# A change to a kernel

A Trainium2 kernel in Tile for eight cores. Each change is traced through the code before it is run; then its result is given, and at the end why.

## The inputs

From the reference program:

~~~python
D_MODEL = 1024
BATCH = 1
SEQ = 128
DEPTH = 1
DEC_BATCH = 1
DEC_SEQ = 2048
PAST_LEN = 128
GRID_W = 64
N_HEADS = 4
HEAD_DIM = 64
V_DIM = 2 * HEAD_DIM
QK_WIDTH = N_HEADS * 2 * HEAD_DIM
ATTN_WIDTH = N_HEADS * V_DIM
CONV_WIDTH = D_MODEL - ATTN_WIDTH
CONV_K = 3
IN_WIDTH = 2 * QK_WIDTH + ATTN_WIDTH + 3 * CONV_WIDTH
D_FF = -(-8 * D_MODEL // (3 * 256)) * 256
ROPE_THETA = 10000.0
Q_BLOCK = 128
EPS = 1e-6
ATTN_SCALE = HEAD_DIM ** -0.5
kernel_name = "hybrid_diffattn_shortconv_dit_step"
_drawn_inputs = setup_float32
def setup_float32(seed: int = 0) -> dict:
    key = jax.random.key(0)
    ks = jax.random.split(key, 24)
    f32 = jnp.float32
    nrm = lambda k, s, sc: jax.random.normal(k, s, f32) * sc
    gain = lambda k, s: 1.0 + 0.1 * jax.random.normal(k, s, f32)
    return {
        "x_prompt": nrm(ks[0], (BATCH, SEQ, D_MODEL), 1.0),
        "x_sample": nrm(ks[1], (DEC_BATCH, DEC_SEQ, D_MODEL), 1.0),
        "cache_k": nrm(ks[2], (DEC_BATCH, DEPTH, PAST_LEN, N_HEADS, 2 * HEAD_DIM), 1.0),
        "cache_v": nrm(ks[3], (DEC_BATCH, DEPTH, PAST_LEN, N_HEADS, V_DIM), 1.0),
        "c": nrm(ks[4], (DEC_BATCH, D_MODEL), 1.0),
        "c_ctx": nrm(ks[5], (D_MODEL,), 1.0),
        "w_ada": nrm(ks[6], (DEPTH, D_MODEL, 6 * D_MODEL), 0.5 * D_MODEL ** -0.5),
        "b_ada": nrm(ks[7], (DEPTH, 6 * D_MODEL), 0.02),
        "g_attn_pre": gain(ks[8], (DEPTH, D_MODEL)),
        "g_attn_post": gain(ks[9], (DEPTH, D_MODEL)),
        "g_ffn_pre": gain(ks[10], (DEPTH, D_MODEL)),
        "g_ffn_post": gain(ks[11], (DEPTH, D_MODEL)),
        "w_in": nrm(ks[12], (DEPTH, D_MODEL, IN_WIDTH), D_MODEL ** -0.5),
        "conv_w": nrm(ks[13], (DEPTH, CONV_K, CONV_WIDTH), CONV_K ** -0.5),
        "conv_b": nrm(ks[14], (DEPTH, CONV_WIDTH), 0.02),
        "lambda_q1": nrm(ks[15], (DEPTH, HEAD_DIM), 0.1),
        "lambda_k1": nrm(ks[16], (DEPTH, HEAD_DIM), 0.1),
        "lambda_q2": nrm(ks[17], (DEPTH, HEAD_DIM), 0.1),
        "lambda_k2": nrm(ks[18], (DEPTH, HEAD_DIM), 0.1),
        "g_subln": gain(ks[19], (DEPTH, V_DIM)),
        "w_out": nrm(ks[20], (DEPTH, D_MODEL, D_MODEL), D_MODEL ** -0.5),
        "w_ffn_in": nrm(ks[21], (DEPTH, D_MODEL, 2 * D_FF), D_MODEL ** -0.5),
        "w_ffn_out": nrm(ks[22], (DEPTH, D_FF, D_MODEL), D_FF ** -0.5),
    }
def setup_float32(seed=0):
    import zlib
    import numpy as np
    out = dict(_drawn_inputs(seed))
    spreads = {}
    factors = {'cache_k': 8.0,
     'cache_v': 8.0,
     'conv_b': 27.271,
     'lambda_q1': 7.626,
     'lambda_k1': 8.0,
     'lambda_q2': 8.0,
     'lambda_k2': 200.0,
     'g_subln': 3.471}
    for name, (base, spread) in spreads.items():
        noise = np.random.default_rng([zlib.crc32(name.encode()), seed]).standard_normal(out[name].shape)
        drawn = base * np.exp(spread * noise) if base else spread * noise
        out[name] = __import__('jax').numpy.asarray(drawn.astype(out[name].dtype))
    for name, factor in factors.items():
        out[name] = (out[name] * factor).astype(out[name].dtype)
    return out
def setup_inputs():
    return {k: jnp.asarray(v).astype(jnp.bfloat16) for k, v in setup_float32(0).items()}
~~~

## The kernel

This version passes the check below. Parts that the changes do not touch are left out, as marked.

~~~python
import math
from contextlib import ExitStack
import numpy as np
import ml_dtypes
import concourse.bass as bass
import concourse.tile as tile
from concourse import mybir
AF = mybir.ActivationFunctionType
OP = mybir.AluOpType
AX = mybir.AxisListType
BF = mybir.dt.bfloat16
F32 = mybir.dt.float32
EPS = 1e-6
GROUPS = [list(range(8))]
D = 1024
NH = 4
NQ = 276
L_MIN, L_MAX = 1e-20, 1e30
LAMBDA_INIT = 0.8 - 0.6 * math.exp(0.0)
def input_shard_spec():
    ax = ("core_a", "core_b", "hbm")
    return {
        "w_ada": (None, ax, None),
        "c": (None, ax),
        "c_ctx": (ax,),
    }
# ... lines 27 to 47 left out
def _consts():
    c = np.zeros((128, 384), np.float32)
    c[:, 0:128] = np.eye(128)
    for i in range(128):
        if i % 32 < 16:
            c[i + 16, 128 + i] = -1.0
        else:
            c[i - 16, 128 + i] = 1.0
    c[:, 256:384] = 1.0
    return c.astype(ml_dtypes.bfloat16)
def _consts32():
    c = np.zeros((128, 4), np.float32)
    for p in range(16):
        c[p, p % 2] = 1.0
    for p in range(128):
        c[p, 2] = 1.0 if (p // 16) % 2 == 0 else 0.0
        c[p, 3] = 0.0 if (p // 16) % 2 == 0 else -1.0
    return c
def kernel(tc, ins, outs):
    nc = tc.nc
    consts = (nc.inline_tensor(_tables(), "rot_tab"), nc.inline_tensor(_consts(), "cst_bf"), nc.inline_tensor(_consts32(), "cst_f32"))
    with tc.sbuf_pool(name="keep", bufs=1) as keep:
        flag = keep.tile([1, 1], mybir.dt.int32, name="flag")
        _layer(tc, ins, outs, consts, flag, False)
        bad = nc.values_load(flag[:], min_val=0, max_val=1)
        with tc.If(bad != 0, preferred_fallthrough_block=False):
            _layer(tc, ins, outs, consts, None, True)
def _layer(tc, ins, outs, consts, flag, safe):
    nc = tc.nc
    V, S, T, P = nc.vector, nc.scalar, nc.tensor, nc.gpsimd
    SP = P if safe else nc.sync
    ET = mybir.EngineType
    xs_d = ins["x_sample"][0]
    xp_d = ins["x_prompt"][0]
    w_in = ins["w_in"][0].rearrange("(k p) n -> p k n", p=128)
    w_out = ins["w_out"][0].rearrange("(k p) n -> p k n", p=128)
    w_f1 = ins["w_ffn_in"][0].rearrange("(k p) n -> p k n", p=128)
    w_f2 = ins["w_ffn_out"][0].rearrange("(k p) n -> p k n", p=128)
    tab_d, cst_d, c32_d = consts
    with ExitStack() as es:
        big = es.enter_context(tc.sbuf_pool(name="big", bufs=1))
        sm = es.enter_context(tc.sbuf_pool(name="sm", bufs=1))
        wk = es.enter_context(tc.sbuf_pool(name="wk", bufs=2))
        ps = es.enter_context(tc.psum_pool(name="ps", bufs=1))
        ms1 = ExitStack()
        ms1.enter_context(tc.manual_schedule())
        def bt(shape, dt, off, name):
            return big.tile(shape, dt, offset=off, name=name)
        def after(a, b):
            tc.add_manual_dep(a.ins, b.ins.name, mybir.DependencyInfo(mybir.DependencyClass.Sync, mybir.DependencyReason.DATA), reason="gate")
        def order(a, b):
            tc.add_manual_dep(a.ins, b.ins.name, mybir.DependencyInfo(mybir.DependencyClass.NoSync, mybir.DependencyReason.DATA), reason="order")
        def ps_s():
            return ps.tile([128, 2, 512], F32, name="S", tag="S", bufs=2)
        def ps_m():
            return ps.tile([128, 512], F32, name="mm", tag="mm", bufs=2)
        def bf8(pt):
            return pt[:].bitcast(BF).rearrange("p (k t) -> p k t", k=8)
        A0, B0, C0, D0, E0, F0 = 0, 24576, 49152, 83200, 128256, 173312
        class Region:
            def __init__(self, lo, hi):
                self.p, self.hi = lo, hi
            def tile(self, shape, dt, name):
                n = 4 if dt == F32 else 2
                for d in shape[1:]:
                    n *= d
                t = big.tile(shape, dt, offset=self.p, name=name)
                self.p += (n + 31) // 32 * 32
                assert self.p <= self.hi, (name, self.p, self.hi)
                return t
        RE = Region(E0 + 32768, E0 + 45056)
        RD = Region(D0 + 39232, E0)
        RA = Region(A0 + 16384, B0)
        RX = Region(A0 + 16384, B0)
# ... lines 122 to 127 left out
        V_all = bt([128, 8, 2, 4, 130], BF, C0 + 17408, "V_all")
        wada = bt([128, 6144], BF, D0, "wada")
        xs = bt([128, 2, 1024], BF, D0 + 12288, "xs")
        xh = bt([20, 1024], BF, D0 + 12288 + 4096, "xh")
# ... lines 132 to 136 left out
        t1s = [RF1.tile([128, 256], BF, f"t1_{i}") for i in range(2)]
        t2s = [RF1.tile([128, 256], BF, f"t2_{i}") for i in range(2)]
        kbs = [RF1.tile([128, 274], BF, f"kb_{i}") for i in range(2)]
        junkt = [RD.tile([128, 1024], BF, f"junk{i}") for i in range(2)]
        kmine = RE.tile([128, 4, 272], BF, "kmine")
        vmine = RE.tile([128, 2, 4, 130], BF, "vmine")
        vpm = RE.tile([16, 512], BF, "vpm")
        VP = RE.tile([128, 512], BF, "VP")
        par = RE.tile([128, 128], BF, "par")
        kcr = RE.tile([128, 4, 128], BF, "kcr")
        lamr = RE.tile([1, 4, 64], BF, "lamr")
        cst = sm.tile([128, 384], BF, name="cst")
        ident, perm, ones = cst[:, 0:128], cst[:, 128:256], cst[:, 256:384]
        c32 = sm.tile([128, 4], F32, name="c32")
        sel = sm.tile([16, 2], BF, name="sel")
        fmine = sm.tile([2, 64], BF, name="fmine")
        fall = sm.tile([16, 64], BF, name="fall")
        tab = bt([128, 514], BF, F0 + 7488, "tab")
        msk = sm.tile([128, 2], BF, name="msk")
        cond = sm.tile([128, 2], BF, name="cond")
        vc = sm.tile([128, 4, 130], BF, name="vc")
        uT = sm.tile([128, 8, NQ], BF, name="uT")
        xT = sm.tile([128, 8, 4, 68], BF, name="xT")
        catT = sm.tile([128, 8, 4, 68], BF, name="catT")
        qz = sm.tile([128, 4, 2, 2, 128], BF, name="qz")
        qpz = RE.tile([128, 4, 128], BF, "qpz")
        epsb = sm.tile([128, 1], F32, name="epsb")
        V.memset(epsb[:], EPS)
        warm = bt([128, 256], BF, F0 + 6400, "warm")
        V.memset(warm[:], 0.0)
        SP.dma_start(cond[:, 0:1], ins["c"][0].unsqueeze(1))
        SP.dma_start(cond[:, 1:2], ins["c_ctx"][:].unsqueeze(1))
        XQ = P if safe else S
        pid_x = XQ.partition_id()
        for a in range(2):
            SP.dma_start(wada[:, 1024 * a:1024 * a + 1024], ins["w_ada"][0, :, 1024 * a:1024 * a + 1024])
            XQ.dma_start(xs[:, a, :], xs_d[bass.ds(pid_x * 256 + 128 * a, 128), :])
        S.preload_act_table_set("natural_log_exp_and_others")
        pid_s = SP.partition_id()
        SP.dma_start(xh[2:18, :], xp_d[bass.ds(pid_s * 16, 16), :])
        SP.dma_start(xh[0:1, :], xs_d[bass.ds((pid_s * 256 + 2047) % 2048, 1), :])
        SP.dma_start(xh[1:2, :], xs_d[bass.ds((pid_s * 256 + 256) % 2048, 1), :])
        SP.dma_start(xh[18:19, :], xp_d[bass.ds((pid_s * 16 + 127) % 128, 1), :])
        SP.dma_start(xh[19:20, :], xp_d[bass.ds((pid_s * 16 + 16) % 128, 1), :])
        SP.dma_start(wkvq[:, :, 512:768], w_in[:, :, 512:768])
        P.dma_start(cst[:], cst_d[:])
        prow = {}
        rows = 0
        plist = []
        for nm, n in (("b_ada", 48), ("g_attn_pre", 8), ("g_attn_post", 8), ("g_ffn_pre", 8), ("g_ffn_post", 8),
                      ("conv_w", 12), ("conv_b", 4), ("g_subln", 1)):
            prow[nm] = rows
            src = ins[nm][0]
            if nm == "conv_w":
                src = src.rearrange("a (r f) -> (a r) f", f=128)
            elif nm == "g_subln":
                src = src.unsqueeze(0)
            else:
                src = src.rearrange("(r f) -> r f", f=128)
            plist.append((rows, n, src))
            rows += n
        nrow = rows
        for r0, n, src in plist[0:2]:
            P.dma_start(par[r0:r0 + n, :], src)
        P.dma_start(c32[:], c32_d[:])
        parB = RE.tile([64, 128], BF, "parB")
        e1 = sm.tile([128, 2], F32, name="e1")
        S.activation(e1[:], cond[:], AF.Exp, scale=-1.0)
        V.tensor_scalar(e1[:], e1[:], 1.0, None, OP.add)
        V.reciprocal(e1[:], e1[:])
        sil = sm.tile([128, 2], BF, name="sil")
        o_sil = V.tensor_tensor(sil[:], e1[:], cond[:], OP.mult)
        def rstd_cols(out, ss, n, scale):
            t = wk.tile(list(out.shape), F32, name="lnt", tag="lnt", bufs=2)
            S.activation(t[:], ss, AF.Ln, bias=epsb[0:n, :], scale=scale)
            return S.activation(out, t[:], AF.Exp, scale=-0.5)
        ces = ExitStack()
        cc = ces.enter_context(tc.collective(replica_groups=GROUPS, sems=6, shared_outs=[G1[:], G2[:], K_all[:], V_all[:], VP[:], fall[:]]))
        def heat(n):
            pw = ps.tile([128, 2, 129], F32, name="acc", tag="acc", bufs=2)[:].rearrange("p a b -> p (a b)")
            for _ in range(n):
                T.matmul(pw[:, 0:256], lhsT=warm[:, 0:128], rhs=warm[:], start=True, stop=True)
        ss = sm.tile([128, 3], F32, name="ss")
        rst = sm.tile([128, 3], F32, name="rst")
# ... lines 221 to 226 left out
        def xn_stat(i, eng):
            n = 128 if i < 2 else 20
            if eng is S:
                q_ = S.activation(junkt[1][0:n, :], xsrc[i], AF.Square, accum_out=ss[0:n, i:i + 1])
            else:
                q_ = V.scalar_tensor_tensor(jk0[0:n, :], xsrc[i], 1.0, xsrc[i], OP.mult, OP.mult, accum_out=ss[0:n, i:i + 1])
            return q_
        def xn_rstd(i):
            n = 128 if i < 2 else 20
            rstd_cols(rst[0:n, i:i + 1], ss[0:n, i:i + 1], n, 1.0 / D)
        def xn_fin(i):
            n = 128 if i < 2 else 20
            V.tensor_scalar(xns[i][0:n, :], xsrc[i], rst[0:n, i:i + 1], None, OP.mult)
        V.memset(vmine[:, :, :, 128:130], 1.0)
        heat(10)
        xn_stat(0, V)
        gp1 = []
        for a in range(2):
            pt = ps_s()
            for b in range(2):
                c0 = 1024 * a + 512 * b
                T.matmul(pt[0:2, b, :], lhsT=sil[:], rhs=wada[:, c0:c0 + 512], start=True, stop=True)
                gp1.append(S.copy(part1[:, c0:c0 + 512], pt[0:2, b, :]))
        i1 = cc.remote_dma_broadcast_einops(G1[:], part1[:], remote_sem=cc.sems[0], repeat="R p f -> S (R p) f")
        xn_stat(1, V)
        xn_rstd(0)
        xn_fin(0)
        ph = ps_m()
        phb = bf8(ph)
        for k in range(8):
            T.transpose(phb[:, k, 0:20], xh[:, 128 * k:128 * k + 128], ident[0:20, 0:20])
        S.activation(sqh[:], phb[:, :, 0:20], AF.Square)
        heat(3)
        for r0, n, src in plist[2:]:
            P.dma_start(parB[r0 - 56:r0 - 56 + n, :], src)
        def gated(dst, src, g):
            d = SP.dma_start(dst, src)
            if g is not None:
                after(d, g)
            return d
        gated(wkvq[:, :, 768:1024], w_in[:, :, 768:1024], gp1[-1])
        SP.dma_start(tab[:], tab_d[bass.ds(pid_s, 1)].squeeze(0))
        SP.dma_start(wkvq[:, :, 1024:1536], w_in[:, :, 1024:1536])
        SP.dma_start(wkvq[:, :, 0:512], w_in[:, :, 0:512])
        SP.dma_start(wada[:, 2048:6144], ins["w_ada"][0, :, 2048:6144])
        def xn_tr(i):
            n = 128
            pt = ps_m()
            pb = bf8(pt)
            for k in range(8):
                T.transpose(pb[:, k, 0:n], xns[i][0:n, 128 * k:128 * k + 128], ident[0:n, 0:n])
            return lambda: V.tensor_copy(xnT[:, :, 128 * i:128 * i + n], pb[:, :, 0:n])
        xn_rstd(1)
        xn_fin(1)
        V.tensor_copy(xhT[:], phb[:, :, 0:20])
        V.tensor_copy(xT[:, :, :, 64:68], phb[:, :, 2:18].rearrange("p k (q t) -> p k q t", q=4))
        V.tensor_copy(sel[:], c32[0:16, 0:2])
        xn_tr(0)()
        pn_ = ps.tile([128, 2, 129], F32, name="acc", tag="acc", bufs=2)
        for k in range(8):
            T.matmul(pn_[:, 0, 0:20], lhsT=ones, rhs=sqh[:, k, :], start=(k == 0), stop=(k == 7))
        rstd_cols(rh[:], pn_[:, 0, 0:20], 128, 1.0 / D)
        ev1 = xn_tr(1)
        V.tensor_tensor(xnT[:, :, 256:276], xhT[:], rh[:].unsqueeze(1).to_broadcast([128, 8, 20]), OP.mult)
        parT = sm.tile([128, 112], F32, name="parT")
        ev1()
        pp = ps_m()
        T.transpose(pp[:, 0:28].bitcast(BF), par[0:56, :], ident[0:56, 0:56])
        V.tensor_copy(parT[:, 0:56], pp[:, 0:28].bitcast(BF))
        def pcol(nm, i=0, n=1):
            return parT[:, prow[nm] + i:prow[nm] + i + n]
        def gather_mod(G, n, b0, name):
            md = sm.tile([128, n, 2], F32, name=name)
            pt = ps_m()
            for i in range(n):
                T.matmul(pt[:, 2 * i:2 * i + 2], lhsT=G[:, 128 * i:128 * i + 128], rhs=sel[:], start=True, stop=True)
            V.tensor_tensor(md[:], pt[:, 0:2 * n].rearrange("p (n c) -> p n c", c=2),
                            parT[:, b0:b0 + n].unsqueeze(2).to_broadcast([128, n, 2]), OP.add)
            return md
        cc.wait_inc(cc.sems[0], i1, acquire=[G1[:]])
        md1 = gather_mod(G1, 16, 0, "md1")
        heat(3)
        Aat = sm.tile([128, 8, 2], F32, name="Aat")
        gb = parT[:, prow["g_attn_pre"]:prow["g_attn_pre"] + 8].unsqueeze(2).to_broadcast([128, 8, 2])
        V.scalar_tensor_tensor(Aat[:], md1[:, 8:16, :], 1.0, gb, OP.add, OP.mult)
        up = bt([128, 8, 18], F32, F0 + 6912, "up")
# ... lines 313 to 320 left out
        def proj(out, w, col, ncol):
            for k in range(8):
                T.matmul(out, lhsT=w[:, k, col:col + 128], rhs=uT[:, k, 0:ncol], start=(k == 0), stop=(k == 7))
        def proj4(col, fin, hook=None):
            def rot(h):
                kb = kbs[h % 2]
                t1, t2 = t1s[h % 2], t2s[h % 2]
                pr = ps_m()
                T.matmul(pr[:, 0:256], lhsT=perm, rhs=kb[:, 0:256], start=True, stop=True)
                V.tensor_tensor(t1[:], kb[:, 0:256], tab[:, 0:256], OP.mult)
                V.tensor_tensor(t2[:], pr[:, 0:256], tab[:, 256:512], OP.mult)
                return fin(h, t1, t2, kb)
            for h in range(4):
                pk = ps_s()
                proj(pk[:, 0, 0:274], wkvq, col + 128 * h, 274)
                S.copy(kbs[h % 2][:], pk[:, 0, 0:274])
# ... lines 337 to 342 left out
        def fin_k(h, t1, t2, kb):
            S.copy(kmine[:, h, 256:272], kb[:, 258:274])
            return V.tensor_tensor(kmine[:, h, 0:256], t1[:], t2[:], OP.add)
        last_k = proj4(512, fin_k)
        for i in range(3):
            n = 128 if i < 2 else 16
            pv = ps_m()
            c0 = 128 * i if i < 2 else 258
            for k in range(8):
# ... lines 352 to 358 left out
            else:
                V.tensor_copy(vpm[:], pv[0:16, :])
        for i, nm in enumerate(("lambda_q1", "lambda_k1", "lambda_q2", "lambda_k2")):
            P.dma_start(lamr[0:1, i, :], ins[nm][:])
        P.dma_start(kcr[:], ins["cache_k"][0, 0])
        P.memset(vc[:, :, 128:130], 1.0)
        P.dma_start(vc[:, :, 0:128], ins["cache_v"][0, 0])
        P.memset(qpz[:], 0.0)
        P.memset(qz[:], 0.0)
# ... lines 368 to 371 left out
        def fin_q(h, t1, t2, qb):
            for m in range(2):
                sl = slice(64 * m, 64 * m + 64)
                fq.append(V.tensor_tensor(qz[sl, h, :, m, :], t1[sl, :].rearrange("p (j q) -> p j q", j=2), t2[sl, :].rearrange("p (j q) -> p j q", j=2), OP.add))
                c = (h * 2 + m) * 16
                P.tensor_copy(qpz[sl, h, c:c + 16], qb[sl, 258:274])
        def raw_x(h):
            if h == 3:
                return
            i = h - 1
            pb = bf8(ps_m())
            for k in range(8):
                T.transpose(pb[:, k, :], xsrc[i][:, 128 * k:128 * k + 128], ident)
            V.tensor_copy(xT[:, :, 2 * i:2 * i + 2, 0:64], pb[:, :, 0:128].rearrange("p k (q t) -> p k q t", q=2))
        last_q = proj4(0, fin_q, raw_x)
        for fh in range(2):
            for s_ in range(3):
                c0 = 512 * s_ + 256 * fh
                gated(wcv[:, :, c0:c0 + 256], w_in[:, :, 1536 + c0:1536 + c0 + 256], fq[0] if (fh, s_) == (0, 0) else None)
        wo = bt([128, 8, 1024], BF, A0, "wo")
        SP.dma_start(wo[:], w_out)
        def part2_mm(a):
            def go():
                for b in range(2):
                    c0 = 1024 * a + 512 * b
                    pt = ps_m()
                    T.matmul(pt[0:2, :], lhsT=sil[:], rhs=wada[:, 2048 + c0:2048 + c0 + 512], start=True, stop=True)
                    V.tensor_copy(part2[:, c0:c0 + 512], pt[0:2, :])
                if a == 3:
                    st["i5"] = cc.remote_dma_broadcast_einops(G2[:], part2[:], remote_sem=cc.sems[4], repeat="R p f -> S (R p) f")
            return go
        last_q()
        pp = ps_m()
        T.transpose(pp[:, 0:32].bitcast(BF)[:, 0:nrow - 56], parB[0:nrow - 56, :], ident[0:nrow - 56, 0:nrow - 56])
        V.tensor_copy(parT[:, 56:nrow], pp[:, 0:32].bitcast(BF)[:, 0:nrow - 56])
        gsub = sm.tile([128, 1], F32, name="gsub")
        V.tensor_scalar(gsub[:], pcol("g_subln"), 1.0 - LAMBDA_INIT, None, OP.mult)
        kcT = bt([128, 4, 128], BF, A0 + 22528, "kcT")
        pb = bf8(ps_m())
        for h in range(4):
            T.transpose(pb[:, h, :], kcr[:, h, :], ident)
        V.tensor_copy(kcT[:], pb[:, 0:4, :])
        lp = RE.tile([1, 2, 64], F32, "lp")
        lv = lamr[:].rearrange("o (a b) d -> o a b d", b=2)
        V.tensor_tensor(lp[:], lv[:, :, 0, :], lv[:, :, 1, :], OP.mult)
        l2 = sm.tile([1, 2], F32, name="l2")
        V.tensor_reduce(l2[:], lp[:], AX.X, OP.add)
        S.activation(l2[:], l2[:], AF.Exp)
        l1 = sm.tile([1, 1], F32, name="l1")
        V.tensor_tensor(l1[:], l2[:, 1:2], l2[:, 0:1], OP.subtract)
        V.tensor_scalar(l1[:], l1[:], -LAMBDA_INIT, None, OP.add)
        one1 = RE.tile([1, 128], F32, "one1")
        V.memset(one1[:], 1.0)
        nlam = sm.tile([128, 1], F32, name="nlam")
        pco = sm.tile([128, 1], F32, name="pco")
        ms1.close()
        es.enter_context(tc.manual_schedule(engines={ET.PE, ET.SP, ET.Pool}))
        def side_lam():
            pl = ps_m()
            T.matmul(pl[:, 0:1], lhsT=one1[:], rhs=l1[:], start=True, stop=True)
            V.tensor_copy(nlam[:], pl[:, 0:1])
            V.tensor_tensor(pco[:], nlam[:], c32[:, 3:4], OP.mult)
            V.tensor_scalar(pco[:], pco[:], -1.0, None, OP.mult)
            V.tensor_tensor(pco[:], pco[:], c32[:, 2:3], OP.add)
        cts = [[RF2.tile([128, NQ], BF, f"ct{i}_{s}") for s in range(4)] + [RF2.tile([128, 274], F32, f"yc{i}")] for i in range(2)]
        def conv_mm(f, s):
            def go():
                pk = ps_m()
                proj(pk[:, 0:NQ], wcv, 512 * s + 128 * f, NQ)
                V.tensor_copy(cts[f % 2][s][:], pk[:, 0:NQ])
                if s == 2:
                    conv_el(f)
            return go
        def conv_el(f):
            bg, cg, xi, z, y = cts[f % 2]
            zh = wk.tile([128, 4], BF, name="zh", tag="zh")
# ... lines 448 to 454 left out
            P.tensor_tensor(z[:, 259:275], cg[:, 258:274], xi[:, 258:274], OP.mult)
            V.tensor_scalar(y[:], z[:, 1:275], pcol("conv_w", 4 + f), pcol("conv_b", f), OP.mult, OP.add)
            V.scalar_tensor_tensor(y[:], z[:, 0:274], pcol("conv_w", f), y[:], OP.mult, OP.add)
            V.scalar_tensor_tensor(y[:], z[:, 2:276], pcol("conv_w", 8 + f), y[:], OP.mult, OP.add)
            V.tensor_tensor(catT[:, 4 + f, :, 0:64], bg[:, 0:256].rearrange("p (j t) -> p j t", j=4), y[:, 0:256].rearrange("p (j t) -> p j t", j=4), OP.mult)
            P.tensor_tensor(catT[:, 4 + f, :, 64:68], bg[:, 258:274].rearrange("p (j t) -> p j t", j=4), y[:, 258:274].rearrange("p (j t) -> p j t", j=4), OP.mult)
# ... lines 461 to 465 left out
        skt = RE.tile([128, 4, 128], BF, "skt")
        KP = kcr
        pp_ = RF4.tile([128, 128], F32, "pp_")
        pa = RF4.tile([128, 128], BF, "pa")
        paT = RF4.tile([128, 128], BF, "paT")
        osq = RF4.tile([128, 64], BF, "osq")
        rp = RF4.tile([128, 64], F32, "rp")
        ot = RF4.tile([128, 64], F32, "ot")
        def side_kp():
            for h in range(4):
                P.tensor_copy(KP[:, h, :].rearrange("p (r t) -> p r t", r=8), K_all[:, :, h, 256:272])
        def side_state():
            pb = bf8(ps_m())
            for h in range(4):
                T.transpose(pb[:, h, :], KP[:, h, :], ident)
            V.tensor_copy(skt[:], pb[:, 0:4, :])
            P.dma_start(outs[2][0, 0], skt[:])
            P.dma_start(outs[3][0, 0].rearrange("t h e -> t (h e)"), VP[:])
        def side_ps():
            pS = ps_m()
            for h in range(4):
                T.matmul(pS[:, 0:128], lhsT=qpz[:, h, :], rhs=KP[:, h, :], start=(h == 0), stop=(h == 3))
            mx = sm.tile([128, 1], F32, name="mx")
            V.tensor_reduce(mx[:], pS[:, 0:128], AX.X, OP.max)
            V.tensor_scalar(mx[:], mx[:], -0.125, None, OP.mult)
            lpr = sm.tile([128, 1], F32, name="lpr")
            S.activation(pp_[:], pS[:, 0:128], AF.Exp, bias=mx[:], scale=0.125, accum_out=lpr[:])
            V.reciprocal(lpr[:], lpr[:])
            V.tensor_tensor(lpr[:], lpr[:], pco[:], OP.mult)
            V.tensor_scalar(pa[:], pp_[:], lpr[:], None, OP.mult)
        def side_pt():
            pt = ps_m()
            T.transpose(pt[:, 0:64].bitcast(BF), pa[:], ident)
            V.tensor_copy(paT[:], pt[:, 0:64].bitcast(BF))
        def side_po():
            po = ps_m()
            for h in range(4):
                for m in range(2):
                    T.matmul(po[:, 16 * h:16 * h + 16], lhsT=VP[:, 128 * h:128 * h + 128], rhs=paT[:, (2 * h + m) * 16:(2 * h + m) * 16 + 16],
                             start=(m == 0), stop=(m == 1))
            S.activation(osq[:], po[:, 0:64], AF.Square)
            V.tensor_copy(ot[:], po[:, 0:64])
        def side_pn():
            pm = ps_m()
            T.matmul(pm[:, 0:64], lhsT=ones, rhs=osq[:], start=True, stop=True)
            rstd_cols(rp[:], pm[:, 0:64], 128, 1.0 / 128)
            V.tensor_tensor(ot[:], ot[:], rp[:], OP.mult)
            V.tensor_scalar(catT[:, 0:4, :, 64:68], ot[:].rearrange("p (h j t) -> p h j t", h=4, j=4), gsub[:], None, OP.mult)
        def bcp(nm):
            return parT[:, prow[nm]:prow[nm] + 8].unsqueeze(2).to_broadcast([128, 8, 2])
        def side_m2b():
            cc.wait_inc(cc.sems[4], st["i5"], acquire=[G2[:]])
            md2 = gather_mod(G2, 32, 16, "md2")
            GA, AFm, GF = [sm.tile([128, 8, 2], F32, name=nm) for nm in ("GA", "AFm", "GF")]
            V.tensor_tensor(GA[:], md2[:, 0:8, :], bcp("g_attn_post"), OP.mult)
            V.scalar_tensor_tensor(AFm[:], md2[:, 16:24, :], 1.0, bcp("g_ffn_pre"), OP.add, OP.mult)
            V.tensor_tensor(GF[:], md2[:, 24:32, :], bcp("g_ffn_post"), OP.mult)
            for nm, src in (("GA", GA[:]), ("AFm", AFm[:]), ("BFm", md2[:, 8:16, :]), ("GF", GF[:])):
                t = sm.tile([128, 8, 68], BF, name=nm + "x")
                P.tensor_copy(t[:, :, 0:64], src[:, :, 0:1].to_broadcast([128, 8, 64]))
                P.tensor_copy(t[:, :, 64:68], src[:, :, 1:2].to_broadcast([128, 8, 4]))
                st[nm] = t
        side_kp()
        x1 = xT
        u2 = uT[:].rearrange("p k t -> p (k t)")[:, 0:2176].rearrange("p (k q t) -> p k q t", k=8, q=4)
        mixs = [bt([128, 8, 136], BF, F0 + 4352 + 2176 * j, f"mix{j}") for j in range(2)]
        sqs = [bt([128, 8, 136], BF, F0 + 2176 * j, f"sq{j}") for j in range(2)]
        def sumsq(sq, w):
            pn = ps_m()
            for f in range(8):
                T.matmul(pn[:, 0:w], lhsT=ones, rhs=sq[:, f, 0:w], start=(f == 0), stop=(f == 7))
            r = wk.tile([128, 136], BF, name="r", tag="r")
            st["rs"] = rstd_cols(r[:, 0:w], pn[:, 0:w], 128, 1.0 / D)
            return r
        def product_pieces(j, w, mm_k):
            mix, sq = mixs[j], sqs[j]
            def piece(fs):
                def go():
                    pm_ = ps_m()
                    n = len(fs)
                    for a, f in enumerate(fs):
                        mm_k(pm_[:, w * a:w * a + w], f)
                    src = pm_[:, 0:n * w].rearrange("p (a t) -> p a t", a=n)
                    S.activation(sq[:, fs[0]:fs[0] + n, 0:w], src, AF.Square)
                    V.tensor_copy(mix[:, fs[0]:fs[0] + n, 0:w], src)
                return go
            return [piece(fs) for fs in (((0, 1, 2), (3, 4, 5), (6, 7)) if w > 128 else ((0, 1, 2, 3), (4, 5, 6, 7)))]
        def wide(t, f0, nf, nq):
            return t[:, f0:f0 + nf, :].unsqueeze(2).to_broadcast([128, nf, nq, 68])
        def resid(q0, nq, mix, r, gate, xo, sqn=None):
            w = 68 * nq
            for f0 in (0, 4):
# ... lines 558 to 560 left out
                V.tensor_tensor(m4, m4, wide(gate, f0, 4, nq), OP.mult)
                if xo is None:
                    ya = sqs[0][:, f0:f0 + 4, :]
                    for o, sl in ((ya[:, :, 0:128], slice(0, 64)), (ya[:, :, 128:136], slice(64, 68))):
# ... lines 565 to 567 left out
                V.tensor_tensor(o, m4, x1[:, f0:f0 + 4, q0:q0 + nq, :], OP.add)
                if sqn is not None:
                    S.activation(sqn[:, f0:f0 + 4, 0:w], o.rearrange("p k q t -> p k (q t)"), AF.Square)
        def make_u2(j):
            q0 = 2 * j
            r = sumsq(sqs[j], 136)
            for f0 in (0, 4):
                un = mixs[j][:, f0:f0 + 4, :]
                u4 = un.rearrange("p k (q t) -> p k q t", q=2)
                V.tensor_tensor(un, x1[:, f0:f0 + 4, q0:q0 + 2, :].rearrange("p k q t -> p k (q t)"), r[:].unsqueeze(1).to_broadcast([128, 4, 136]), OP.mult)
                V.tensor_tensor(u4, u4, wide(st["AFm"], f0, 4, 2), OP.mult)
                V.tensor_tensor(u2[:, f0:f0 + 4, q0:q0 + 2, :], u4, wide(st["BFm"], f0, 4, 2), OP.add)
        def mo(j):
            def f_(out, f):
                for k in range(8):
                    T.matmul(out, lhsT=wo[:, k, 128 * f:128 * f + 128], rhs=catT[:, k, 2 * j:2 * j + 2, :].rearrange("p q t -> p (q t)"),
                             start=(k == 0), stop=(k == 7))
            return f_
        def norm_a(j):
            def go():
                r = sumsq(sqs[j], 136)
                resid(2 * j, 2, mixs[j], r, st["GA"], x1, sqs[j])
            return go
        def ktile(h, kt):
            if kt == 16:
                return kcT[:, h, :]
            r, a = kt // 2, kt % 2
            return K_all[:, r, h, 128 * a:128 * a + 128]
        def vtile(h, kt):
            if kt == 16:
                return vc[:, h, 0:129]
            r, a = kt // 2, kt % 2
            return V_all[:, r, a, h, 0:129]
        pTs = [RA.tile([128, 4, 2, 128], BF, f"pT{i}") for i in range(3)]
        lall = sm.tile([128, 2, 4, 2], F32, name="lall")
        on_ = bt([128, 128], F32, A0 + 23552, "on_")
        jk_ = bt([128, 128], BF, A0 + 24064, "jk_")
        def finish_head(j, h, acc):
            rl = wk.tile([128, 2], F32, name="rl", tag="rl")
            V.tensor_copy(lall[:, j, h, :], acc[:, :, 128])
            V.reciprocal(rl[:], lall[:, j, h, :])
            V.tensor_scalar(rl[:, 1:2], rl[:, 1:2], nlam[:], None, OP.mult)
            on = on_
            os_ = wk.tile([128, 1], F32, name="os_", tag="os_")
            V.tensor_scalar(on[:], acc[:, 1, 0:128], rl[:, 1:2], None, OP.mult)
            V.scalar_tensor_tensor(on[:], acc[:, 0, 0:128], rl[:, 0:1], on[:], OP.mult, OP.add)
            jk = jk_
            V.scalar_tensor_tensor(jk[:], on[:], 1.0, on[:], OP.mult, OP.mult, accum_out=os_[:])
            ro = wk.tile([128, 1], F32, name="ro", tag="ro")
            ob = wk.tile([128, 128], BF, name="ob", tag="ob")
            def mid():
                rstd_cols(ro[:], os_[:], 128, 1.0 / 128)
                V.tensor_scalar(ob[:], on[:], ro[:], None, OP.mult)
            def tail():
                pb = bf8(ps_m())
                T.transpose(pb[:, 0, :], ob[:], ident)
                V.tensor_scalar(catT[:, h, 2 * j:2 * j + 2, 0:64], pb[:, 0, :].rearrange("p (q t) -> p q t", q=2), gsub[:], None, OP.mult)
            return mid, tail
        KT = [[0, 1, 2, 3], [4, 5, 6, 7], [8, 9, 10], [11, 12, 13], [14, 15, 16]]
        chunks = [(j, h, c) for j in range(2) for h in range(4) for c in range(5)]
        fill = [(i, part2_mm(i)) for i in range(4)]
        fill += [(4, side_state), (5, side_lam), (6, side_ps), (8, side_pt), (9, side_po), (11, side_pn)]
        fill += [(11 + i, conv_mm(i // 3, i % 3)) for i in range(12)]
        fill.append((23, side_m2b))
        fill += [(27 + i, g) for i, g in enumerate(product_pieces(0, 136, mo(0)))] + [(31, norm_a(0)), (35, lambda: make_u2(0))]
        accs = {}
        pend = []
        tails = {}
        def pv(j, h, c, pT):
            if c == 0:
                accs[j, h] = ps.tile([128, 2, 129], F32, name="acc", tag="acc", bufs=2)
            acc = accs[j, h]
            for b, kt in enumerate(KT[c]):
                for m in range(2):
                    T.matmul(acc[:, m, :], lhsT=pT[:, b, m, :], rhs=vtile(h, kt), start=(kt == 0 and m == 0), stop=(kt == 16), skip_group_check=True)
            if c == 4:
                tails[j, h] = finish_head(j, h, acc)
        def attend():
            for ci, (j, h, c) in enumerate(chunks):
                n = len(KT[c])
                pc = ps_s()
                pf = pc[:].rearrange("p a b -> p (a b)").rearrange("p (k m q) -> p k m q", k=4, m=2)
                for b, kt in enumerate(KT[c]):
                    T.matmul(pf[:, b], lhsT=ktile(h, kt), rhs=qz[:, h, j], start=True, stop=True)
                pT = pTs[ci % 3]
# ... lines 653 to 655 left out
                if c == 1 and ci >= 10:
                    tails[divmod(ci // 5 - 2, 4)][1]()
                if fill and ci >= fill[0][0]:
                    fill.pop(0)[1]()
                pend.append((j, h, c, pT))
                if len(pend) > 2:
                    pv(*pend.pop(0))
            while pend:
                pv(*pend.pop(0))
        def attend_safe():
            for j in range(2):
                for h in range(4):
                    diag = row_max(j, h)
                    acc = ps_m()[:, 0:258].rearrange("p (m e) -> p m e", m=2)
                    for c in range(5):
                        pc = ps_s()
                        pf = pc[:].rearrange("p a b -> p (a b)").rearrange("p (k m q) -> p k m q", k=4, m=2)
                        n = len(KT[c])
                        for b, kt in enumerate(KT[c]):
                            T.matmul(pf[:, b], lhsT=ktile(h, kt), rhs=qz[:, h, j], start=True, stop=False)
                            T.matmul(pf[:, b], lhsT=ones, rhs=diag, start=False, stop=True)
                        pT = pTs[c % 3]
                        S.activation(pT[:, 0:n], pf[:, 0:n], AF.Exp, scale=0.125)
                        for b, kt in enumerate(KT[c]):
                            for m in range(2):
                                T.matmul(acc[:, m, :], lhsT=pT[:, b, m, :], rhs=vtile(h, kt), start=(kt == 0 and m == 0), stop=(kt == 16), skip_group_check=True)
                    for t in finish_head(j, h, acc):
                        t()
        def row_max(j, h):
            dg = mixs[1][:].rearrange("p k t -> p (k t)")[:, 0:256]
            mx = wk.tile([128, 10], F32, name="mxr", tag="mxr", bufs=1)
            for m in range(2):
                lq = qz[:, h, j, m, :]
                for r0 in range(0, 10, 4):
                    pc = ps_s()
                    nr = min(4, 8 - r0)
                    for i in range(0, nr, 2):
                        for b in range(2):
                            T.matmul(pc[:, i // 2, 256 * b:256 * b + 256], lhsT=lq, rhs=K_all[:, r0 + i + b, h, 0:256], start=True, stop=True)
                    if nr > 0:
                        V.tensor_reduce(mx[:, 5 * m + r0 // 4:5 * m + r0 // 4 + 1], pc[:].rearrange("p a b -> p (a b)"), AX.X, OP.max)
                    else:
                        T.matmul(pc[:, 0, 0:128], lhsT=lq, rhs=kcT[:, h, :], start=True, stop=True)
                        V.tensor_reduce(mx[:, 5 * m + 2:5 * m + 3], pc[:, 0, 0:128], AX.X, OP.max)
                V.tensor_reduce(mx[:, 5 * m + 4:5 * m + 5], mx[:, 5 * m:5 * m + 3], AX.X, OP.max)
                V.tensor_scalar(dg[:, 128 * m:128 * m + 128], ident, mx[:, 5 * m + 4:5 * m + 5], -1.0, OP.mult, OP.mult)
            return dg
        if safe:
            for _, g in fill[:23]:
                g()
            attend_safe()
            for _, g in fill[23:]:
                g()
            fill = []
        else:
            attend()
        assert not fill
        w_o1 = product_pieces(1, 136, mo(1))
        w1a = bt([128, 8, 2, 11, 128], BF, D0, "w1a")
        w1b = bt([128, 8, 2, 11, 128], BF, E0, "w1b")
        w2a = bt([128, 12, 1024], BF, B0, "w2a")
        w2b = bt([128, 10, 1024], BF, C0, "w2b")
        hT = [bt([128, 22, 136], BF, C0 + 20480 + 5984 * j, f"hT{j}") for j in range(2)]
        for g, wt in enumerate((w1a, w1b)):
            for k in range(0, 8, 4):
                for s in range(2):
                    SP.dma_start(wt[:, k:k + 4, s].rearrange("p k i f -> p k (i f)"),
                                 w_f1[:, k:k + 4, 2816 * s + 1408 * g:2816 * s + 1408 * g + 1408])
        SP.dma_start(w2a[:], w_f2[:, 0:12, :])
        SP.dma_start(w2b[:], w_f2[:, 12:22, :])
        sil_state = {}
        NEXP = 3
        def ffn_tile(j, ip):
            pg = ps_s()
            for b in range(2):
                i = 2 * ip + b
# ... lines 732 to 737 left out
            sg = wk.tile([128, 2, 136], BF, name="sg", tag="sg")
            if j == 0 or ip < NEXP:
                e = wk.tile([128, 2, 136], F32, name="se", tag="lnt", bufs=2)
                S.copy(sg[:], gate)
                V.tensor_tensor(sg[:], up_, sg[:], OP.mult)
                S.activation(e[:], gate, AF.Exp, scale=-1.0)
                V.tensor_scalar(e[:], e[:], 1e18, None, OP.min)
                S.activation(e[:], e[:], AF.Ln, bias=1.0)
                S.activation(e[:], e[:], AF.Exp, scale=-1.0)
# ... lines 747 to 764 left out
        if not safe:
            ok = sm.tile([128, 16], BF, name="ok")
            lf = lall[:].rearrange("p j h m -> p (j h m)")
            V.tensor_scalar(ok[:], lf, L_MIN, None, OP.is_ge)
            V.scalar_tensor_tensor(ok[:], lf, L_MAX, ok[:], OP.is_le, OP.mult)
        ffn_tile(0, 2)
        norm_a(1)()
        if not safe:
            pk_ = ps_m()
            T.matmul(pk_[0:2, 0:16], lhsT=ones[:, 0:2], rhs=ok[:], start=True, stop=True)
            cnt = sm.tile([2, 1], F32, name="cnt")
            V.tensor_reduce(cnt[:], pk_[0:2, 0:16], AX.X, OP.add)
            V.tensor_scalar(fmine[:], cnt[:].to_broadcast([2, 64]), 2047.5, None, OP.is_lt)
            i6 = cc.remote_dma_broadcast_einops(fall[:], fmine[:], remote_sem=cc.sems[5], repeat="R p f -> S (R p) f")
            cc.wait_inc(cc.sems[5], i6, acquire=[fall[:]])
# ... lines 780 to 785 left out
        if not safe:
            pk_ = ps_m()
            T.matmul(pk_[0:1, 0:1], lhsT=fall[:, 0:1], rhs=ones[0:16, 0:1], start=True, stop=True)
            V.tensor_scalar(flag[:], pk_[0:1, 0:1], 0.5, None, OP.is_gt)
        for i in range(8, 11):
            ffn_tile(0, i)
        yT = u2
        GF = st["GF"]
        def m2(j, c0, w):
            def f_(out, f):
                for k in range(22):
                    wt, kk = (w2a, k) if k < 12 else (w2b, k - 12)
                    T.matmul(out, lhsT=wt[:, kk, 128 * f:128 * f + 128], rhs=hT[j][:, k, c0:c0 + w], start=(k == 0), stop=(k == 21))
            return f_
        def out_norm():
            resid(0, 2, mixs[0], sumsq(sqs[0], 136), GF, None)
        def token_major(src, n, dst):
            pt = ps_m()
            pb = bf8(pt)
            for k in range(8):
                T.transpose(pb[0:n, k, :], src(k), ident)
            V.tensor_copy(dst[:, 0:512], pt[0:n, 0:256].bitcast(BF))
            S.copy(dst[:, 512:1024], pt[0:n, 256:512].bitcast(BF))
        def gather(cg, i, dst, src):
            a = cg.remote_dma_broadcast_einops(dst, src, remote_sem=cg.sems[i], repeat="R p f -> S p R f")
            cg.wait_inc(cg.sems[i], a, acquire=[dst])
# ... lines 812 to 829 left out
        gather(cgA, 0, gatA[:], ysA)
        SP.dma_start(os_d[0:128], gatA[:])
        cga.close()
        ffn_tile(1, 5)
        token_major(lambda k: sqs[0][:, k, 128:136], 8, ysP)
        for i in range(6, 11):
            ffn_tile(1, i)
        tb2 = S.preload_act_table_set("natural_log_exp_and_others")
        order(tb2, sil_state["last"])
        gatP = bt([8, 8, 1024], BF, D0, "gatP")
        gats = [bt([n, 8, 1024], BF, D0 + 16384 * (i + 1), f"gat{i}") for i, n in enumerate((100, 36))]
        cgB = es.enter_context(tc.collective(replica_groups=GROUPS, sems=3, shared_outs=[gatP[:]] + [g[:] for g in gats]))
        gather(cgB, 2, gatP[:], ysP)
        SP.dma_start(op_d[0:8], gatP[:])
        yf = yT[:, :, 2:4, :].rearrange("p k q t -> p k (q t)")
        xf = x1[:, :, 2:4, :].rearrange("p k q t -> p k (q t)")
        cols = ((0, 100), (100, 36))
        def piece_norm(i):
            c0, w = cols[i]
            parts = [(f0, a, b) for f0 in (0, 4) for a, b in (((0, 68), (68, 100)) if i == 0 else ((0, 36),))]
            ms = [(mixs[i][:, f0:f0 + 4, a:b], f0, a, b, (c0 + a) % 68) for f0, a, b in parts]
            for m, f0, a, b, g in ms:
                V.tensor_tensor(m, m, GF[:, f0:f0 + 4, g:g + b - a], OP.mult)
            r_ = sumsq(sqs[i], w)
            order(st["rs"], tb2)
            for f0 in (0, 4):
                m = mixs[i][:, f0:f0 + 4, 0:w]
                V.tensor_tensor(m, m, r_[:, 0:w].unsqueeze(1).to_broadcast([128, 4, w]), OP.mult)
                V.tensor_tensor(yf[:, f0:f0 + 4, c0:c0 + w], m, xf[:, f0:f0 + 4, c0:c0 + w], OP.add)
        def piece_send(i):
            c0, w = cols[i]
            token_major(lambda k: yf[:, k, c0:c0 + w], w, ysb[i])
            gather(cgB, i, gats[i][:], ysb[i])
            if i == 0:
                SP.dma_start(os_d[128:192], gats[0][0:64])
                SP.dma_start(op_d[8:12], gats[0][64:68])
                SP.dma_start(os_d[192:224], gats[0][68:100])
            else:
                SP.dma_start(os_d[224:256], gats[1][0:32])
                SP.dma_start(op_d[12:16], gats[1][32:36])
# ... lines 870 to 879 left out
~~~

## The check

Each version is built for the chip and then run in the instruction-level simulator with its race detector on. The run must end, and the outputs must be finite and agree with the reference within bounds. A version can fail by a data race, a semaphore race, a deadlock, NaN or inf, wrong values, a read of memory that it has not written, or a refusal by the build. The simulator fills memory that was never written with NaN and refuses most reads of bytes that still belong to an earlier tile. Tile gives a tile its slot at its first write; tiles of one tag take their slots in the order in which the code first writes them, while other ready work may be reordered; a deadlock over slots is found when the kernel is built.

## Change 1, to the kernel above

~~~diff
--- before.py
+++ after.py
@@ -166,14 +166,15 @@
         V.memset(warm[:], 0.0)
         SP.dma_start(cond[:, 0:1], ins["c"][0].unsqueeze(1))
         SP.dma_start(cond[:, 1:2], ins["c_ctx"][:].unsqueeze(1))
+        S.preload_act_table_set("natural_log_exp_and_others")
         XQ = P if safe else S
         pid_x = XQ.partition_id()
+        SP.dma_start(wada[:, 0:1024], ins["w_ada"][0, :, 0:1024])
         for a in range(2):
-            SP.dma_start(wada[:, 1024 * a:1024 * a + 1024], ins["w_ada"][0, :, 1024 * a:1024 * a + 1024])
             XQ.dma_start(xs[:, a, :], xs_d[bass.ds(pid_x * 256 + 128 * a, 128), :])
-        S.preload_act_table_set("natural_log_exp_and_others")
         pid_s = SP.partition_id()
         SP.dma_start(xh[2:18, :], xp_d[bass.ds(pid_s * 16, 16), :])
+        SP.dma_start(wada[:, 1024:2048], ins["w_ada"][0, :, 1024:2048])
         SP.dma_start(xh[0:1, :], xs_d[bass.ds((pid_s * 256 + 2047) % 2048, 1), :])
         SP.dma_start(xh[1:2, :], xs_d[bass.ds((pid_s * 256 + 256) % 2048, 1), :])
         SP.dma_start(xh[18:19, :], xp_d[bass.ds((pid_s * 16 + 127) % 128, 1), :])
@@ -251,8 +252,7 @@
         xn_stat(1, V)
         xn_rstd(0)
         xn_fin(0)
-        ph = ps_m()
-        phb = bf8(ph)
+        phb = ps_s()[:, 0, :].bitcast(BF).rearrange("p (k t) -> p k t", k=8)
         for k in range(8):
             T.transpose(phb[:, k, 0:20], xh[:, 128 * k:128 * k + 128], ident[0:20, 0:20])
         S.activation(sqh[:], phb[:, :, 0:20], AF.Square)
@@ -281,6 +281,10 @@
         V.tensor_copy(xhT[:], phb[:, :, 0:20])
         V.tensor_copy(xT[:, :, :, 64:68], phb[:, :, 2:18].rearrange("p k (q t) -> p k q t", q=4))
         V.tensor_copy(sel[:], c32[0:16, 0:2])
+        parT = sm.tile([128, 112], F32, name="parT")
+        pp = ps.tile([128, 2, 129], F32, name="acc", tag="acc", bufs=2)[:].rearrange("p a b -> p (a b)")
+        T.transpose(pp[:, 0:28].bitcast(BF), par[0:56, :], ident[0:56, 0:56])
+        V.tensor_copy(parT[:, 0:56], pp[:, 0:28].bitcast(BF))
         xn_tr(0)()
         pn_ = ps.tile([128, 2, 129], F32, name="acc", tag="acc", bufs=2)
         for k in range(8):
@@ -288,11 +292,7 @@
         rstd_cols(rh[:], pn_[:, 0, 0:20], 128, 1.0 / D)
         ev1 = xn_tr(1)
         V.tensor_tensor(xnT[:, :, 256:276], xhT[:], rh[:].unsqueeze(1).to_broadcast([128, 8, 20]), OP.mult)
-        parT = sm.tile([128, 112], F32, name="parT")
         ev1()
-        pp = ps_m()
-        T.transpose(pp[:, 0:28].bitcast(BF), par[0:56, :], ident[0:56, 0:56])
-        V.tensor_copy(parT[:, 0:56], pp[:, 0:28].bitcast(BF))
         def pcol(nm, i=0, n=1):
             return parT[:, prow[nm] + i:prow[nm] + i + n]
         def gather_mod(G, n, b0, name):
@@ -400,17 +400,18 @@
                 if a == 3:
                     st["i5"] = cc.remote_dma_broadcast_einops(G2[:], part2[:], remote_sem=cc.sems[4], repeat="R p f -> S (R p) f")
             return go
-        last_q()
-        pp = ps_m()
-        T.transpose(pp[:, 0:32].bitcast(BF)[:, 0:nrow - 56], parB[0:nrow - 56, :], ident[0:nrow - 56, 0:nrow - 56])
-        V.tensor_copy(parT[:, 56:nrow], pp[:, 0:32].bitcast(BF)[:, 0:nrow - 56])
         gsub = sm.tile([128, 1], F32, name="gsub")
-        V.tensor_scalar(gsub[:], pcol("g_subln"), 1.0 - LAMBDA_INIT, None, OP.mult)
+        def side_par():
+            pp = ps_m()
+            T.transpose(pp[:, 0:32].bitcast(BF)[:, 0:nrow - 56], parB[0:nrow - 56, :], ident[0:nrow - 56, 0:nrow - 56])
+            V.tensor_copy(parT[:, 56:nrow], pp[:, 0:32].bitcast(BF)[:, 0:nrow - 56])
+            V.tensor_scalar(gsub[:], pcol("g_subln"), 1.0 - LAMBDA_INIT, None, OP.mult)
         kcT = bt([128, 4, 128], BF, A0 + 22528, "kcT")
-        pb = bf8(ps_m())
-        for h in range(4):
-            T.transpose(pb[:, h, :], kcr[:, h, :], ident)
-        V.tensor_copy(kcT[:], pb[:, 0:4, :])
+        def side_kc():
+            pb = bf8(ps_m())
+            for h in range(4):
+                T.transpose(pb[:, h, :], kcr[:, h, :], ident)
+            V.tensor_copy(kcT[:], pb[:, 0:4, :])
         lp = RE.tile([1, 2, 64], F32, "lp")
         lv = lamr[:].rearrange("o (a b) d -> o a b d", b=2)
         V.tensor_tensor(lp[:], lv[:, :, 0, :], lv[:, :, 1, :], OP.mult)
@@ -625,10 +626,10 @@
             return mid, tail
         KT = [[0, 1, 2, 3], [4, 5, 6, 7], [8, 9, 10], [11, 12, 13], [14, 15, 16]]
         chunks = [(j, h, c) for j in range(2) for h in range(4) for c in range(5)]
-        fill = [(i, part2_mm(i)) for i in range(4)]
-        fill += [(4, side_state), (5, side_lam), (6, side_ps), (8, side_pt), (9, side_po), (11, side_pn)]
-        fill += [(11 + i, conv_mm(i // 3, i % 3)) for i in range(12)]
-        fill.append((23, side_m2b))
+        cm = [conv_mm(i // 3, i % 3) for i in range(12)]
+        fill = [last_q, side_kc, side_par] + [part2_mm(i) for i in range(4)] + [side_state, side_lam, side_ps, cm[0], side_pt, side_po, cm[1], side_pn] + cm[2:]
+        fill = list(enumerate(fill))
+        fill.append((25, side_m2b))
         fill += [(27 + i, g) for i, g in enumerate(product_pieces(0, 136, mo(0)))] + [(31, norm_a(0)), (35, lambda: make_u2(0))]
         accs = {}
         pend = []
@@ -701,10 +702,10 @@
                 V.tensor_scalar(dg[:, 128 * m:128 * m + 128], ident, mx[:, 5 * m + 4:5 * m + 5], -1.0, OP.mult, OP.mult)
             return dg
         if safe:
-            for _, g in fill[:23]:
+            for _, g in fill[:26]:
                 g()
             attend_safe()
-            for _, g in fill[23:]:
+            for _, g in fill[26:]:
                 g()
             fill = []
         else:
~~~

### Trace

1. The diff, in order.
- Preamble: `S.preload_act_table_set` moves ahead of the `xs` loads. The two `wada` column loads are unrolled, and columns 1024:2048 are issued after `xh[2:18, :]`. Touches `wada`, `xs`, and the SP and ACT queues.
- `phb` becomes half of an `S` tile instead of an `mm` tile.
- `parT` and the transpose of `par[0:56]` move ahead of `xn_tr(0)`, and `pp` takes tag `acc`.
- `last_q()` leaves the straight line. The `parB` transpose plus `gsub` become `side_par`, and the `kcr` transpose becomes `side_kc`.
- `fill` is rebuilt: 25 entries indexed 0..24, then `side_m2b` at 25.
- The safe path uses `fill[:26]` and `fill[26:]`.

2. `wada` loads. `wada` is [128, 6144] BF at D0, 12288 bytes, so it ends exactly where `xs` starts at `D0 + 12288`. The pieces 0:1024 and 1024:2048 cover the columns that the `part1` loop reads (`c0 = 1024 * a + 512 * b`, at most 1536:2048). The rest, 2048:6144, is still loaded later. Nobody loses a writer. The preload changes place only among ACT-queue instructions, and the first activation, `e1`, still comes later.

3. `phb` in tag `S`. Does a slot cycle arise? The `part1` loop takes S tiles 0 and 1, and `S.copy` reads both. `phb` is S tile 2 and reuses the first slot after the two `a = 0` copies, which were issued earlier. Its readers are `S.activation(sqh...)`, `xhT` and the `xT` copy. The next S user is `proj4`'s `pk`, written after all of them. `ps_s()[:, 0, :]` is 512 F32, which is 1024 BF, which rearranges to 8 by 128; `phb[:, k, 0:20]` is in range. It closes.

4. `parT` early. The `acc` users in order are heat, heat, `pp`, `pn_`, heat, with two slots. `pp` is [128, 258] F32 after the rearrange, and `pp[:, 0:28].bitcast(BF)` gives 56 BF columns for a 56-row transpose. Its copy to `parT` is issued before `xn_tr(0)()`, so nothing holds `pp` until a later PE instruction. `par[0:56]` is filled by `plist[0:2]` (48 + 8 rows) on Pool long before. `pn_` takes the other slot in rotation. It closes.

5. `last_q` at fill index 0. Under the loop, `if fill and ci >= fill[0][0]: fill.pop(0)[1]()` pops at most one entry per trip, so `last_q` runs at ci = 0. It is the rotation of h = 3 (proj4's deferred lines are partly left out). It writes `qz[:, 3]`, first read by chunk (0, 3, 0) at ci = 15, and `qpz[:, 3]`, read by `side_ps` at ci = 9. Does anything reuse `tab`, `kbs` or `t1s` first? `cts` and `pp_` get their first writes at later indices, and a slot goes by first write. `tab` spans F0 + 7488 to 8516 and lies under `mixs[1]` (F0 + 6528 to 8704), which is written only by the j = 1 pieces, or by `row_max` after `fill[:26]`. It closes.

6. `side_par` at ci = 2. It writes `parT[:, 56:nrow]` and `gsub`. The first readers of `conv_w` columns are in `conv_el`, after cm[2] (index 15 or later). `gsub` is read by `side_pn` at 14 and by the tails, which start with ci >= 10. `bcp` needs rows 56 and up at index 25. It closes.

7. `side_kc` at ci = 1. Its source is `kcr`, which holds `cache_k`. The destination `kcT` is first read by `ktile(h, 16)` in chunk c = 4, at ci = 4, so the destination comes in time. Does the source still hold the cache? The code has `KP = kcr`, and `side_kp` does
`P.tensor_copy(KP[:, h, :].rearrange("p (r t) -> p r t", r=8), K_all[:, :, h, 256:272])`.
The call `side_kp()` stands in the straight line before `x1 = xT`, hence before `attend()`. In the old order the `kcr` transposes preceded it. In the new order they follow it. So dependency tracking orders the transposes after the overwrite, and `kcT` receives the transpose of the gathered prompt keys instead of the cache keys. Every sample query scores tile 16 against wrong keys. The values are finite, wrong, and the same on every schedule. Both layers run it so, since `fill[:26]` in the safe path also comes after `side_kp()`.

8. `side_lam` in the new list. Indices: 0 `last_q`, 1 `side_kc`, 2 `side_par`, 3 to 6 `part2_mm(0..3)`, 7 `side_state`, 8 `side_lam`, 9 `side_ps`, 10 cm[0], 11 `side_pt`, 12 `side_po`, 13 cm[1], 14 `side_pn`, 15 to 24 cm[2:]. The old index of `side_lam` was 5. Who reads `nlam`? `finish_head` does:
`V.tensor_scalar(rl[:, 1:2], rl[:, 1:2], nlam[:], None, OP.mult)`.
`pv` calls it directly at c == 4, outside `mid` and `tail`. Trips by hand: after ci = 0, `pend` has 1 entry; after ci = 1, 2; at ci = 2 it reaches 3, and `pv` takes chunk 0. Chunk k is therefore taken at ci = k + 2, and chunk 4, which is (0, 0, 4), at ci = 6.

9. At ci = 6 the order is: the fill pop gives `part2_mm(3)`, then the append, then `pv(0, 0, 4)`, then `finish_head(0, 0)`, which reads `nlam`. The only writer of `nlam` is `V.tensor_copy(nlam[:], pl[:, 0:1])` inside `side_lam`, which runs at ci = 8. In the old order that was ci = 5, one trip before the read. Could the scheduler reorder the write ahead? Dependencies follow code order, so an earlier read cannot wait on a later write. `nlam` is a single `sm` tile with one allocation per layer, so no other write has filled it, and its slot is not even given at the time of the read. The first layer call has `safe=False`, so this path is the one built and run first. Lines 653 to 655 are left out, but they sit before the fill pop in the loop, and `nlam` is written in `side_lam` as printed.

10. Does head (0, 0) alone suffer? Head (0, 1) finishes with chunk 9 at ci = 11, after index 8. So only the first head reads it too early. `pco` goes with `side_lam` and is read by `side_ps` at 9: in order.

11. Remaining places. `side_state` at 7 reads `KP` and `VP`, both ready. `part2_mm(3)` at 6 sends `i5`; `side_m2b` at 25 waits on it, and the first `wide(st["GA"]...)` use is `norm_a(0)` at 31. `product_pieces` at 27 needs `catT` of j = 0: the conv pieces end at 24 and the tails of j = 0 are taken at c == 1 two heads later, so head 3 closes at ci = 26. The safe slice holds 25 + 1 = 26 entries, ending with `side_m2b`, as 22 + 1 = 23 did before. There `side_lam` precedes `attend_safe`, so the early read does not occur in that copy.

12. Weighing. Two faults are certain on every schedule: the early `nlam` read and the overwritten `kcr`. The second shows only when outputs are compared. The first is a read of a tile with no earlier write, met at the first head of the run; if only its NaN fill were noticed, that would follow from the same read. The forecast is a failure by a read of memory never written.

Verdict before the run: it reads memory that it has not written, or goes out of bounds (chance of passing: 2 in 100).

### Result

The version read memory that it had not written, or went out of bounds.

~~~text
concourse.bass_interp.WorkerFailure: Worker process crashed during simulation: 1 (exit code 1), 2 (exit code 1), 3 (exit code 1), 7 (exit code 1), 8 (exit code 1)
Worker 1 raised RuntimeError: Attempt to read data for sbuf tensor nlam_541 (id: 73) accessed memory that's uninitialized
(The other workers' errors are in this exception's `raised`, and on stderr.)
~~~

## Trying a fix

Steps 8 and 9 found it: nlam_541 is nlam, read at ci = 6 while side_lam stands at index 8. The repair puts side_lam at 3. Step 7's overwritten kcr is mended too: side_kp moves behind the cache transposes, ahead of every reader of KP.

~~~diff
--- before.py
+++ after.py
@@ -413,4 +413,5 @@
                 T.transpose(pb[:, h, :], kcr[:, h, :], ident)
             V.tensor_copy(kcT[:], pb[:, 0:4, :])
+            side_kp()
         lp = RE.tile([1, 2, 64], F32, "lp")
         lv = lamr[:].rearrange("o (a b) d -> o a b d", b=2)
@@ -527,5 +528,4 @@
                 P.tensor_copy(t[:, :, 64:68], src[:, :, 1:2].to_broadcast([128, 8, 4]))
                 st[nm] = t
-        side_kp()
         x1 = xT
         u2 = uT[:].rearrange("p k t -> p (k t)")[:, 0:2176].rearrange("p (k q t) -> p k q t", k=8, q=4)
@@ -628,5 +628,5 @@
         chunks = [(j, h, c) for j in range(2) for h in range(4) for c in range(5)]
         cm = [conv_mm(i // 3, i % 3) for i in range(12)]
-        fill = [last_q, side_kc, side_par] + [part2_mm(i) for i in range(4)] + [side_state, side_lam, side_ps, cm[0], side_pt, side_po, cm[1], side_pn] + cm[2:]
+        fill = [last_q, side_kc, side_par, side_lam] + [part2_mm(i) for i in range(4)] + [side_state, side_ps, cm[0], side_pt, side_po, cm[1], side_pn] + cm[2:]
         fill = list(enumerate(fill))
         fill.append((25, side_m2b))
~~~

It should pass. nlam is written at ci = 3, before its read at ci = 6, and kcT takes the cache before Pool refills kcr at ci = 1, ahead of side_state at 8 and side_ps at 9. The list keeps 26 entries, so the safe slices still fit. The risk is in left-out lines: cm[0] and cm[1] now fall between uses of the RF4 tiles. Chance of passing: 86 in 100.

The patched version passed the check.

The patched version passes, which confirms that `nlam` is written before its read. It was not run on a chip. The patch cures the fault. It gives up one trip for the four `part2_mm` entries and `side_state`, and the early place of the `side_kp()` copies. No run tested the `side_kp()` hunk alone, so it is not proven. Where the RF4 tiles lie is set in left-out lines.

## Why change 1 failed

The deciding rule is that a read traced before the only write of its bytes gets unwritten bytes, because dependencies follow code order. It comes from the code and the message. Before the change, index 5 for `side_lam`, one trip ahead of the read, protected the line.

The second rule is that a move of a read past a later overwrite of the same tile changes what is read. Here `KP = kcr` shares one tile, and the straight-line order protected it before. No run shows that second fault alone.

A chip would be harmed: the second map of head (0, 0) would be scaled by whatever those bytes held, and the `ok` test reads only `lall`, so the code itself would not notice.

The trace in hindsight. Steps 8 and 9 decided it and hold. Step 5 says that `mixs[1]` "is written only by the j = 1 pieces, or by `row_max`". That is loose, since `norm_a(1)` and `piece_norm(1)` write there too, but both come after `attend()`, and the lines left out cannot be checked. Step 5 also rested on a partly left-out `proj4`. Step 7 holds by the code: the patched version calls `side_kp()` after the transposes, and neither result tests that fault by itself.

To carry over. When straight-line work is moved into a list that a loop pops one entry per trip, compare each entry's new index with the trip of the first read of what it writes, and check whether code left in the straight line now overwrites what it reads.
